# A change to a kernel

A Trainium2 kernel in raw Bass. Each change is traced through the code before it is run; then its result is given, and at the end why.

## The inputs

From the reference program:

~~~python
D_MODEL = 1024
BATCH = 1
SEQ = 2048
DEPTH = 1
DEC_BATCH = 1
DEC_SEQ = 32
PAST_LEN = 512
CHUNK = 64
PAST_CHUNKS = 8
ATT_WINDOW = PAST_CHUNKS * CHUNK
BAND = ATT_WINDOW + CHUNK
MIX_W = D_MODEL
ATT_W = MIX_W // 2
CONV_W = MIX_W - ATT_W
HEAD_DIM = 64
N_HEADS = ATT_W // HEAD_DIM
REL_CLIP = 128
N_REL = 2 * REL_CLIP + 1
CONV_WIDTH = 31
CONV_HIST = CONV_WIDTH - 1
D_FF = -(-8 * D_MODEL // (3 * 256)) * 256
PLE_DIM = 256
IN_COLS = 3 * ATT_W + 2 * CONV_W
EPS = 1e-6
NEG = -1e30
kernel_name = 'hybrid_chunk_attn_conformer_conv_step'
_drawn_inputs = setup_inputs
def setup_inputs(seed: int = 0) -> dict:
    key = jax.random.key(seed)
    ks = jax.random.split(key, 23)
    rows = min(ATT_WINDOW, PAST_LEN)
    def nrm(k, shape, scale):
        return jax.random.normal(k, shape, jnp.float32) * scale
    return {
        'x_prompt': nrm(ks[0], (BATCH, SEQ, D_MODEL), 1.0),
        'x_sample': nrm(ks[1], (DEC_BATCH, DEC_SEQ, D_MODEL), 1.0),
        'p_prompt': nrm(ks[2], (DEPTH, BATCH, SEQ, PLE_DIM), 1.0),
        'p_sample': nrm(ks[3], (DEPTH, DEC_BATCH, DEC_SEQ, PLE_DIM), 1.0),
        'cache_k': nrm(ks[4], (DEPTH, DEC_BATCH, rows, N_HEADS, HEAD_DIM), 1.0),
        'cache_v': nrm(ks[5], (DEPTH, DEC_BATCH, rows, N_HEADS, HEAD_DIM), 0.5),
        'state_conv': nrm(ks[6], (DEPTH, DEC_BATCH, CONV_HIST, CONV_W), 0.5),
        'g_mix': 1.0 + nrm(ks[7], (DEPTH, D_MODEL), 0.02),
        'w_in': nrm(ks[8], (DEPTH, D_MODEL, IN_COLS), D_MODEL ** -0.5),
        'q_gain': 1.0 + nrm(ks[9], (DEPTH, HEAD_DIM), 0.02),
        'k_gain': 1.0 + nrm(ks[10], (DEPTH, HEAD_DIM), 0.02),
        'rel_bias': nrm(ks[11], (DEPTH, N_HEADS, N_REL), 0.1),
        'conv_w': nrm(ks[12], (DEPTH, CONV_WIDTH, CONV_W), CONV_WIDTH ** -0.5),
        'conv_b': nrm(ks[13], (DEPTH, CONV_W), 0.01),
        'conv_ln_g': 1.0 + nrm(ks[14], (DEPTH, CONV_W), 0.02),
        'conv_ln_b': nrm(ks[15], (DEPTH, CONV_W), 0.01),
        'w_out': nrm(ks[16], (DEPTH, MIX_W, D_MODEL), MIX_W ** -0.5),
        'g_ffn': 1.0 + nrm(ks[17], (DEPTH, D_MODEL), 0.02),
        'w_gate_up': nrm(ks[18], (DEPTH, D_MODEL, 2 * D_FF), D_MODEL ** -0.5),
        'w_down': nrm(ks[19], (DEPTH, D_FF, D_MODEL), D_FF ** -0.5),
        'g_ple': 1.0 + nrm(ks[20], (DEPTH, D_MODEL), 0.02),
        'w_ple_gate': nrm(ks[21], (DEPTH, D_MODEL, D_MODEL), D_MODEL ** -0.5),
        'w_ple_proj': nrm(ks[22], (DEPTH, PLE_DIM, D_MODEL), PLE_DIM ** -0.5),
    }
def setup_inputs(seed=0):
    import zlib
    import numpy as np
    out = dict(_drawn_inputs(seed))
    spreads = {}
    factors = {'q_gain': 31.469,
     'rel_bias': 8.0,
     'conv_b': 7.398,
     'conv_ln_g': 6.148,
     'conv_ln_b': 25.997,
     'g_ffn': 4.444,
     'g_ple': 64.0}
    for name, (base, spread) in spreads.items():
        noise = np.random.default_rng([zlib.crc32(name.encode()), seed]).standard_normal(out[name].shape)
        drawn = base * np.exp(spread * noise) if base else spread * noise
        out[name] = __import__('jax').numpy.asarray(drawn.astype(out[name].dtype))
    for name, factor in factors.items():
        out[name] = (out[name] * factor).astype(out[name].dtype)
    return out
~~~

## The kernel

This version passes the check below. Parts that the changes do not touch are left out, as marked.

~~~python
from contextlib import ExitStack
import concourse.bass as bass
from concourse import mybir
F32 = mybir.dt.float32
F32R = mybir.dt.float32r
ACT = mybir.ActivationFunctionType
ALU = mybir.AluOpType
AX = mybir.AxisListType
P = 128
D = 1024
SEQ, DEC = 2048, 32
NT = SEQ + DEC
NB = 5
N = NT // NB
KD = D // P
AW = 512
CT = AW // P
HEADS, HD = 8, 64
CHUNK, PAST = 64, 512
# ... lines 20 to 26 left out
TG = 104
NG = N // TG
# ... lines 29 to 31 left out
CW = 32
NCH = N // CW
BW = 5 * P
EXT = 767
def build(nc, t):
    with ExitStack() as ctx:
        def sb(name, shape, dt=F32, until=None):
            return (until or ctx).enter_context(nc.sbuf_tensor(name, shape, dt))
        def dram(name, shape, dt):
            return nc.dram_tensor(name, shape, dt, kind="Internal").ap()
        c = {
            "vec": sb("vec", [P, NVEC]), "ones": sb("ones", [P, P]), "ident": sb("ident", [P, P]),
            "eps": sb("eps", [P, 1]), "gq8": sb("gq8", [P, 1]),
            "gw": sb("gw", [P, CT, NCH, HIST + CW]),
# ... lines 46 to 54 stand in the diff
        with ExitStack() as middle:
            c["bias"] = sb("bias", [P, HEADS, BW], until=middle)
# ... lines 57 to 63 left out
def gw_load(sp, t, gw, w, ch, arrived):
    rows = t["o_g"].rearrange("(c p) n -> p c n", p=P)
    at = w * N + ch * CW if ch < NCH - 1 else w * N + ((w >> 2) * HIST + ch * CW)
# ... lines 67 to 101 left out
    mm = None
# ... lines 103 to 112 left out
        self.lo = ctx.enter_context(nc.sbuf_tensor(f"{tag}w_lo", [P, 2, kmax, P], F32R))
# ... lines 114 to 117 left out
    def load(self, sp, src, slot, kts):
        sp.dma_start(self.raw[:, slot, 0:kts, :].rearrange("p k c -> p (k c)"), src).then_inc(self.loaded[slot], 16)
    def high(self, act, v, pair, slot, kts):
        act.wait_ge(self.loaded[slot], pair * 16 + 16)
        act.wait_ge(self.used, v + 1)
        self.nc.scalar.activation(self.hi[:, slot, 0:kts, :], self.raw[:, slot, 0:kts, :],
                                  ACT.Copy).then_inc(self.hi_done, 1)
    def low(self, pool, v, slot, kts):
        pool.wait_ge(self.hi_done, v + 1)
        self.nc.gpsimd.tensor_tensor(self.lo[:, slot, 0:kts, :], self.raw[:, slot, 0:kts, :],
                                     self.hi[:, slot, 0:kts, :].bitcast(F32), ALU.subtract).then_inc(self.lo_done, 1)
def wrapped(b):
    return (b + 1) % NB
def project(nc, t, c, s):
    NU = 20
    QK, VU, GU = 8, 8, 12
    FIN = 10
    with ExitStack() as ctx:
        def sb(name, shape, dt=F32):
            return ctx.enter_context(nc.sbuf_tensor("a_" + name, shape, dt))
        def ps(name, shape):
            return ctx.enter_context(nc.psum_tensor("a_" + name, shape, F32))
        def sem(name):
            return ctx.enter_context(nc.semaphore("a_" + name))
# ... lines 142 to 153 left out
        zn = sb("zn", [P, 2, N])
# ... lines 155 to 161 stand in the diff
        room = c["gw"][:, :, :, :].rearrange("p c a b -> p (c a b)")
        cr, crh, crl = room[:, 0:CQ], room[:, CQ:2 * CQ].bitcast(F32R), room[:, 2 * CQ:3 * CQ].bitcast(F32R)
        zero = sb("zero", [P, CT, HIST])
        acc = ps("acc", [P, 2, 512])
        ps_rs = ps("ps_rs", [P, 512])
        ps_ss = ps("ps_ss", [P, 512])
        ps_bc = ps("ps_bc", [P, 2, 512])
        ps_vt = ps("ps_vt", [P, 2, 512])
# ... lines 170 to 175 left out
        v_tr, v_out, vh_out, vl_out = sem("v_tr"), sem("v_out"), sem("vh_out"), sem("vl_out")
        sig_out, glu_out = sem("sig_out"), sem("glu_out")
        st_qk = [sem("st_q"), sem("st_k")]
        st_v = sem("st_v")
# ... lines 180 to 191 left out
        def _(sp):
# ... lines 193 to 201 left out
            sp.dma_start(c["bias"][:, :, :], bass.AP(ext.tensor, P - 1, [[EXT - 1, P], [P * EXT, HEADS], [1, BW]])).then_inc(c["bias_in"], 16)
            sp.dma_start(t["o_ck"], t["ck_rows"]).then_inc(passed, 16)
            sp.dma_start(t["o_cv"], t["cv_rows"]).then_inc(passed, 16)
# ... lines 205 to 214 stand in the diff
                    if i == 2:
                        sp.wait_ge(x_hi, b * KD + KD)
                        sp.wait_ge(x_lo, b * KD + KD)
                        sp.dma_start(x[:, :, :].rearrange("p k n -> p (k n)"),
                                     t["x"][bass.ds(wrapped(b) * P, P), :]).then_inc(x_in, 16)
# ... lines 220 to 224 left out
                    if i == 9:
                        sp.wait_ge(cr_lo, b + 2)
                        for dst, src in ((s["ch"], crh), (s["cl"], crl)):
                            sp.dma_start(dst[:, bass.ds((b % 4) * CQ, CQ)], src.bitcast(F32)).then_inc(st_cr, 16)
                    if FIN <= i < FIN + QK:
                        j = i - FIN
# ... lines 231 to 244 stand in the diff
                        m = (i - GU) // 2
                        sp.wait_ge(glu_out, b * CT + (m + 2))
                        rows, cut = slice(m * P, (m + 1) * P), N - DEC
                        sp.dma_start(t["o_g"][rows, bass.ds(b * N + HIST, cut)],
                                     glu[:, m % 2, 0:cut]).then_inc(st_glu[m % 2], 16)
                        sp.dma_start(t["o_g"][rows, bass.ds(b * N + (b >> 2) * HIST + (HIST + cut), DEC)],
# ... lines 251 to 263 stand in the diff
                act.wait_ge(x_in, n_in)
                nc.scalar.activation(xsq[:, :, :], x[:, :, :], ACT.Square).then_inc(x_sq, 1)
            def split_x(k):
                nc.scalar.activation(uh[:, k, :], x[:, k, :], ACT.Identity,
                                     scale=vec[:, V_GMIX + k:V_GMIX + k + 1]).then_inc(x_hi, 1)
            def sqrt_rs(n):
                act.wait_ge(rs_mm, n)
                nc.scalar.activation(sd[:, :], ps_rs[:, 0:N], ACT.Sqrt, scale=1.0 / D,
                                     bias=c["eps"][:, :]).then_inc(rs_sd, 1)
# ... lines 273 to 281 left out
            with act.Fori(0, NB) as b:
                for i in range(NU):
# ... lines 284 to 305 left out
                    if i == QK:
                        act.wait_ge(ss_mm, b * QK + QK)
                        nc.scalar.activation(sd16[:, :], ps_ss[0:16, 0:N], ACT.Sqrt, scale=1.0 / HD,
                                             bias=c["eps"][0:16, :]).then_inc(ss_sd, 1)
                        sqrt_rs(b + 2)
                    if i == QK + 1:
                        act.wait_ge(ss_r, b + 1)
                        nc.scalar.activation(r16h[:, :], r16[:, :], ACT.Copy).then_inc(r_hi, 1)
# ... lines 314 to 323 stand in the diff
                        act.wait_ge(zn_out, b * QK + (j + 1))
                        nc.scalar.activation(znh[:, q, :], zn[:, q, :], ACT.Copy).then_inc(znh_out, 1)
# ... lines 326 to 338 left out
        def _(dve):
# ... lines 340 to 359 left out
            with dve.Fori(0, NB) as b:
                for i in range(NU):
# ... lines 362 to 380 left out
                    if i == QK + 1:
                        dve.wait_ge(r_hi, b + 1)
                        nc.vector.tensor_tensor(r16l[:, :], r16[:, :], r16h[:, :].bitcast(F32), ALU.subtract).then_inc(r_lo, 1)
                    if i == 7:
                        dve.wait_ge(cr_hi, b + 1)
                        nc.vector.tensor_tensor(crl, cr, crh.bitcast(F32), ALU.subtract).then_inc(cr_lo, 1)
                    if i == QK:
                        dve.wait_ge(ss_sd, b + 1)
# ... lines 389 to 406 stand in the diff
                        dve.wait_ge(znh_out, b * QK + (j + 1))
                        nc.vector.tensor_tensor(znl[:, q, :], zn[:, q, :], znh[:, q, :].bitcast(F32),
                                                ALU.subtract).then_inc(znl_out, 1)
# ... lines 410 to 417 left out
        def _(pe):
# ... lines 419 to 423 left out
            with pe.Fori(0, NB) as b:
                for i in range(NU):
# ... lines 426 to 450 left out
                    if VU < i <= VU + CT:
# ... lines 452 to 455 left out
                        for g in range(NG):
                            tr = nc.tensor.transpose(ps_vt[0:TG, m % 2, g * P:(g + 1) * P],
                                                     z[:, (i - 1) % 2, g * TG:(g + 1) * TG], c["ident"][:, :])
                        tr.then_inc(v_tr, 1)
                    if FIN <= i < FIN + QK:
# ... lines 461 to 465 left out
                        nc.tensor.matmul(ps_bc[:, j % 2, 0:N], selT[:, j, :], r16l[:, :], start=False,
# ... lines 467 to 474 stand in the diff
        def ps(name, shape):
            return ctx.enter_context(nc.psum_tensor("b_" + name, shape, F32))
# ... lines 477 to 525 stand in the diff
            whole = [(a, P, 0, 2 * PQ) for a in range(lo1, 5)]
            return whole + [(a, P, 0, PQ) for a in range(lo, lo1)] + [(5, P, PQ, PQ)]
        def parts(u):
# ... lines 529 to 604 stand in the diff
            pool.wait_ge(gw_in, 16 * NCH)
            n = 0
            for ct in range(CT):
                yc = y[:, ct, :].rearrange("p (a b) -> p a b", b=CW)
                w0 = V_CW + ct * TAPS
                nc.gpsimd.tensor_scalar(yc, gw[:, ct, :, 0:CW], vec[:, w0:w0 + 1],
                                        vec[:, V_CB + ct:V_CB + ct + 1], ALU.mult, ALU.add).then_inc(cv_step, 1)
            for k in range(1, TAPS):
                for ct in range(CT):
# ... lines 614 to 617 left out
                    nc.gpsimd.tensor_scalar(tc, gw[:, ct, :, k:k + CW], vec[:, wk:wk + 1], 0.0,
                                            ALU.mult, ALU.add).then_inc(cv_step, 1)
                    pool.wait_ge(cv_step, CT + 2 * n + 1)
                    nc.gpsimd.tensor_tensor(yc, yc, tc, ALU.add).then_inc(cv_step, 1)
                    n += 1
        @block.vector
        def _(dve):
# ... lines 625 to 790 stand in the diff
    GU = [OU, OU + HU]
    DU = [g + 2 * HF for g in GU]
    E0 = OU + 2 * HU
    NU = E0 + KD
# ... lines 795 to 797 left out
    with ExitStack() as ctx:
        def sb(name, shape, dt=F32):
            return ctx.enter_context(nc.sbuf_tensor("c_" + name, shape, dt))
        def ps(name, shape):
            return ctx.enter_context(nc.psum_tensor("c_" + name, shape, F32))
        def sem(name):
            return ctx.enter_context(nc.semaphore("c_" + name))
        ring = WeightRing(nc, ctx, "c_", HF)
        h = sb("h", [P, KD, N])
        mh, ml = (sb(n, [P, KD, N], F32R) for n in ("mh", "ml"))
        uh, ul = (sb(n, [P, KD, N], F32R) for n in ("uh", "ul"))
        hh, hl = (sb(n, [P, HF, N], F32R) for n in ("hh", "hl"))
# ... lines 810 to 828 left out
        stored = [sem("stored0"), sem("stored1")]
# ... lines 830 to 854 left out
        def phases(eng, b, step, fstep, cut=0, peel=0, first=0):
# ... lines 856 to 1219 left out
    part = [wi[AW * i:AW * (i + 1)] for i in range(5)]
# ... lines 1221 to 1256 left out
    heads = (1, 1, PAST, HEADS, HD)
# ... lines 1258 to 1261 left out
~~~

## The check

Each version is built for the chip and then run in the instruction-level simulator with its race detector on. The run must end, and the outputs must be finite and agree with the reference within bounds. A version can fail by a data race, a semaphore race, a deadlock, NaN or inf, wrong values, a read of memory that it has not written, or a refusal by the build. The simulator fills memory that was never written with NaN and refuses most reads of bytes that still belong to an earlier tile.

## Change 1, to the kernel above

~~~diff
--- before.py
+++ after.py
@@ -46,9 +46,9 @@
             "y": sb("y", [P, CT, N]),
         }
         s = {
-            "qh": dram("qh_d", (AW, NT), F32), "ql": dram("ql_d", (AW, NT), F32),
+            "q2": dram("q2_d", (HEADS * P, NT), F32),
             "kh": dram("kh_d", (AW, NT), F32), "kl": dram("kl_d", (AW, NT), F32),
-            "vh": dram("vh_d", (NT, AW), F32), "vl": dram("vl_d", (NT, AW), F32),
+            "v2": dram("v2_d", (NT, HEADS * P), F32),
             "mh": dram("mh_d", (AW, NT), F32), "ml": dram("ml_d", (AW, NT), F32),
             "ch": dram("ch_d", (P, 2 * CT * PAST), F32), "cl": dram("cl_d", (P, 2 * CT * PAST), F32),
         }
@@ -155,7 +155,7 @@
         znh, znl = sb("znh", [P, 2, N], F32R), sb("znl", [P, 2, N], F32R)
         z = sb("z", [P, 2, N])
         vt = sb("vt", [TG, NG, AW])
-        vh, vl = sb("vh", [TG, NG, AW], F32R), sb("vl", [TG, NG, AW], F32R)
+        v2 = sb("v2", [TG, NG, HEADS, 2, HD], F32R)
         sig = sb("sig", [P, N])
         glu = sb("glu", [P, 2, N])
         CQ = CT * PAST // 2
@@ -205,10 +205,10 @@
             sp.dma_start(t["o_g"][:, HIST + SEQ:HIST + SEQ + HIST], t["state"]).then_inc(passed, 16)
             sp.wait_ge(zeroed, 1)
             sp.dma_start(t["o_g"].rearrange("(c p) n -> p c n", p=P)[:, :, 0:HIST], zero[:, :, :]).then_inc(passed, 16)
-            sp.sem_inc(st_v, 48)
+            sp.sem_inc(st_v, 32)
             sp.sem_inc(st_cr, 32)
             for q in range(2):
-                sp.sem_inc(st_qk[q], (32, 48)[q])
+                sp.sem_inc(st_qk[q], (64, 48)[q])
                 sp.sem_inc(st_glu[q], 32)
             with sp.Fori(0, NB) as b:
                 for i in range(NU):
@@ -231,14 +231,20 @@
                         m, q = j // 2, j % 2
                         rows = slice(m * P, (m + 1) * P)
                         sp.wait_ge(znl_out, b * QK + (j + 1))
-                        sp.dma_start(s["qk"[q] + "h"][rows, bass.ds(b * N, N)], znh[:, q, :].bitcast(F32)).then_inc(st_qk[q], 16)
-                        sp.dma_start(s["qk"[q] + "l"][rows, bass.ds(b * N, N)], znl[:, q, :].bitcast(F32)).then_inc(st_qk[q], 16)
+                        if q == 0:
+                            for hh in range(2):
+                                for part, src in ((0, znh), (HD, znl)):
+                                    r0 = (2 * m + hh) * P + part
+                                    sp.dma_start(s["q2"][r0:r0 + HD, bass.ds(b * N, N)],
+                                                 src[hh * HD:(hh + 1) * HD, q, :].bitcast(F32)).then_inc(st_qk[q], 16)
                         if q:
+                            sp.dma_start(s["kh"][rows, bass.ds(b * N, N)], znh[:, q, :].bitcast(F32)).then_inc(st_qk[q], 16)
+                            sp.dma_start(s["kl"][rows, bass.ds(b * N, N)], znl[:, q, :].bitcast(F32)).then_inc(st_qk[q], 16)
                             sp.dma_start(t["o_k"][rows, bass.ds(b * N, N)], zn[:, q, :]).then_inc(st_qk[q], 16)
                     if i == VU + CT:
                         sp.wait_ge(vl_out, b * CT + CT)
-                        for dst, src in ((t["o_v"], vt[:, :, :]), (s["vh"], vh[:, :, :].bitcast(F32)),
-                                         (s["vl"], vl[:, :, :].bitcast(F32))):
+                        for dst, src in ((t["o_v"], vt[:, :, :]),
+                                         (s["v2"], v2[:, :, :, :, :].rearrange("p g h x d -> p g (h x d)").bitcast(F32))):
                             sp.dma_start(dst[bass.ds(b * N, N), :].rearrange("(g p) d -> p g d", p=TG),
                                          src).then_inc(st_v, 16)
                     if i > GU and i % 2:
@@ -251,13 +257,13 @@
                                      glu[:, m % 2, cut:N]).then_inc(st_glu[m % 2], 16)
             for q in range(2):
                 sp.wait_ge(ring.loaded[q], 16 * (NU * NB // 2 + 2))
-                sp.wait_ge(st_qk[q], (32, 48)[q] * (1 + NB * CT))
+                sp.wait_ge(st_qk[q], (64, 48)[q] * (1 + NB * CT))
                 sp.wait_ge(st_glu[q], 32 * (1 + 2 * NB))
             sp.wait_ge(x_in, 16 * NB)
             sp.wait_ge(cr_in, 16 * NB)
             sp.wait_ge(st_cr, 32 * (NB + 1))
             sp.wait_ge(passed, 16 * 4)
-            sp.wait_ge(st_v, 48 * (NB + 1))
+            sp.wait_ge(st_v, 32 * (NB + 1))
         @block.scalar
         def _(act):
             def square_x(n_in):
@@ -314,10 +320,9 @@
                     if VU < i <= VU + CT:
                         m = i - 1 - VU
                         act.wait_ge(v_tr, b * CT + (m + 1))
-                        act.wait_ge(st_v, b * 48 + 48)
-                        nc.scalar.activation(vh[:, :, m * P:(m + 1) * P],
-                                             ps_vt[0:TG, m % 2, :].rearrange("p (g d) -> p g d", g=NG),
-                                             ACT.Copy).then_inc(vh_out, 1)
+                        act.wait_ge(st_v, b * 32 + 32)
+                        tr = ps_vt[0:TG, m % 2, :].rearrange("p (g h d) -> p g h d", g=NG, h=2)
+                        nc.scalar.activation(v2[:, :, 2 * m:2 * m + 2, 0, :], tr, ACT.Copy).then_inc(vh_out, 1)
                     if FIN <= i < FIN + QK:
                         j = i - FIN
                         q = j % 2
@@ -389,18 +394,18 @@
                         nc.vector.reciprocal(r16[:, :], sd16[:, :]).then_inc(ss_r, 1)
                     if VU < i <= VU + CT:
                         m = i - 1 - VU
-                        cols = slice(m * P, (m + 1) * P)
                         tr = ps_vt[0:TG, m % 2, :].rearrange("p (g d) -> p g d", g=NG)
+                        heads = slice(2 * m, 2 * m + 2)
                         dve.wait_ge(vh_out, b * CT + (m + 1))
-                        nc.vector.tensor_copy(vt[:, :, cols], tr).then_inc(v_out, 1)
-                        nc.vector.tensor_tensor(vl[:, :, cols], tr, vh[:, :, cols].bitcast(F32),
-                                                ALU.subtract).then_inc(vl_out, 1)
+                        nc.vector.tensor_copy(vt[:, :, m * P:(m + 1) * P], tr).then_inc(v_out, 1)
+                        nc.vector.tensor_tensor(v2[:, :, heads, 1, :], tr.rearrange("p g (h d) -> p g h d", h=2),
+                                                v2[:, :, heads, 0, :].bitcast(F32), ALU.subtract).then_inc(vl_out, 1)
                     if FIN <= i < FIN + QK:
                         j = i - FIN
                         q = j % 2
                         gain = vec[:, V_GK:V_GK + 1] if q else c["gq8"][:, :]
                         dve.wait_ge(bc_mm, b * QK + (j + 1))
-                        dve.wait_ge(st_qk[q], (b * CT + (j // 2 + 1)) * (32, 48)[q])
+                        dve.wait_ge(st_qk[q], (b * CT + (j // 2 + 1)) * (64, 48)[q])
                         nc.vector.scalar_tensor_tensor(zn[:, q, :], zqk[:, j, :], gain, ps_bc[:, q, 0:N],
                                                        ALU.mult, ALU.mult).then_inc(zn_out, 1)
                         dve.wait_ge(zn_out, b * QK + (j + 1))
@@ -467,8 +472,8 @@
                                          stop=True).then_inc(bc_mm, 1)
 def attend(nc, t, c, s):
     PQ, GT, WIN, PW = P, 6, 6 * P, BW
-    UG = 2 * HEADS
-    HP = HEADS // 2
+    NS, NR = 3, 6
+    NI = 9 * HEADS
     with ExitStack() as ctx:
         def sb(name, shape, dt=F32):
             return ctx.enter_context(nc.sbuf_tensor("b_" + name, shape, dt))
@@ -477,49 +482,46 @@
         def sem(name):
             return ctx.enter_context(nc.semaphore("b_" + name))
         bias, bias_in = c["bias"], c["bias_in"]
-        qh, ql = (sb(n, [P, HP, 2 * PQ], F32R) for n in ("qh", "ql"))
-        kh, kl = (sb(n, [P, 2, HP, WIN], F32R) for n in ("kh", "kl"))
-        vh, vl = (sb(n, [P, 2, GT, AW], F32R) for n in ("vh", "vl"))
+        q2 = sb("q2", [P, NS, 2 * PQ], F32R)
+        kh2, kl2 = (sb(n, [P, NS, WIN], F32R) for n in ("kh2", "kl2"))
+        v2 = sb("v2", [P, NS, GT, P], F32R)
         pr = sb("pr", [P, 3, PW])
-        nmx, rsum, rinv = sb("nmx", [P, 3]), sb("rsum", [P, 3]), sb("rinv", [P, 3])
-        pth, ptl = (sb(n, [P, 2, GT, 2, 2 * PQ], F32R) for n in ("pth", "ptl"))
-        ath, atl = (sb(n, [P, 2, 2 * PQ], F32R) for n in ("ath", "atl"))
+        nmx, rsum, rinv = sb("nmx", [P, 3]), sb("rsum", [P, 3]), sb("rinv", [P, NR, HD])
+        pth, ptl = (sb(n, [P, 2, GT, 2 * PQ], F32R) for n in ("pth", "ptl"))
+        vlow, osum, att = (sb(n, [HD, 2, 2 * PQ]) for n in ("vlow", "osum", "att"))
+        ath, atl = (sb(n, [HD, 2, 2 * PQ], F32R) for n in ("ath", "atl"))
         tmp = sb("tmp", [P, N])
         ps_s = ps("ps_s", [P, 2, 2, 512])
         ps_t = ps("ps_t", [P, 2, 512])
-        ps_o = ps("ps_o", [P, 2, 2, 2 * PQ])
+        ps_o = ps("ps_o", [P, 2, 512])
         masked, gw_in = sem("masked"), sem("gw_in")
-        win_in = [sem("win_in0"), sem("win_in1")]
-        q_in = [sem(f"q_in{hp}") for hp in range(HP)]
-        sc_turn, q_turn = sem("sc_turn"), sem("q_turn")
-        qk_done, sc_done, ex_done, rinv_done, pn_done, tr_done = (sem(n) for n in (
-            "qk_done", "sc_done", "ex_done", "rinv_done", "pn_done", "tr_done"))
-        pth_done, ptl_done, pv_done, ath_done, atl_done = (sem(n) for n in (
-            "pth_done", "ptl_done", "pv_done", "ath_done", "atl_done"))
+        item_in = [sem(f"item_in{k}") for k in range(NS)]
+        qk_done, sc_done, ex_done, rinv_done, tr_done = (sem(n) for n in (
+            "qk_done", "sc_done", "ex_done", "rinv_done", "tr_done"))
+        pth_done, ptl_done, pv_done = sem("pth_done"), sem("ptl_done"), sem("pv_done")
+        vlow_done, osum_done, att_done, ath_done, atl_done = (sem(n) for n in (
+            "vlow_done", "osum_done", "att_done", "ath_done", "atl_done"))
         stored = [sem("stored0"), sem("stored1")]
         cv_step = sem("cv_step")
-        def pair(j, first):
-            return {"q0": j * PQ, "j": j, "mq": PQ, "tile0": first, "keys": [P] * (j + 5 - first),
-                    "bias0": (first - j) * P}
-        FIRST = [{"g": g, "slot": g % 2, "pairs": [pair(j, 4 - 2 * g) for j in range(2)]} for g in range(2)]
-        SAMPLE = {"g": 8, "slot": 0,
-                  "pairs": [{"q0": 0, "j": 0, "mq": DEC, "tile0": 0, "keys": [P] * 4 + [DEC], "bias0": 0}]}
-        def inner(it):
-            return [{"g": it * 2 + (2 + k), "slot": k, "pairs": [pair(j, j) for j in range(2)]} for k in range(2)]
-        def sections(eng, run):
-            run(FIRST, 0, 0, 0)
-            with eng.Fori(0, 3) as it:
-                run(inner(it), it * (2 * UG) + 2 * UG, it * (2 * HP) + 2 * HP, it * 2 + 2)
-            run([SAMPLE], 8 * UG, 8 * HP, 8)
-        def units(groups):
-            return [{**p, "slot": g["slot"], "hp": hp, "hh": hh, "g": g["g"], "group": k, "w": sum(p["keys"]),
-                     "quad": k * HP + hp}
-                    for k, g in enumerate(groups) for hp in range(HP) for p in g["pairs"] for hh in range(2)]
-        def out_at(us, i):
-            per = 4 if us[0]["mq"] == P else 2
-            return i // per - 1 + 1 if i % per == per - 1 and i // per >= 1 else 0
-        def products(g):
-            ps_ = g["pairs"]
+        def item(n):
+            g, h = divmod(n, HEADS)
+            if g == 8:
+                return {"n": n, "g": g, "h": h, "first": 0, "wd": DEC,
+                        "pairs": [{"j": 0, "mq": DEC, "tile0": 0, "keys": [P] * 4 + [DEC], "bias0": 0}]}
+            first = max(0, 4 - 2 * g)
+            pairs = []
+            for j in range(2):
+                lo = max(first, j)
+                pairs.append({"j": j, "mq": PQ, "tile0": lo, "keys": [P] * (j + 5 - lo), "bias0": (lo - j) * P})
+            return {"n": n, "g": g, "h": h, "first": first, "wd": 2 * PQ, "pairs": pairs}
+        items = [item(n) for n in range(NI)]
+        us = [{**p, "n": it["n"], "h": it["h"], "q0": p["j"] * PQ, "w": sum(p["keys"]),
+               "last": p is it["pairs"][-1]} for it in items for p in it["pairs"]]
+        NU = len(us)
+        unit0 = [min(i for i, u in enumerate(us) if u["n"] == n) for n in range(NI)]
+        per = [len(it["pairs"]) for it in items]
+        def products(it):
+            ps_ = it["pairs"]
             if len(ps_) == 1:
                 return [(k, wd, 0, DEC) for k, wd in enumerate(ps_[0]["keys"])]
             lo, lo1 = ps_[0]["tile0"], ps_[1]["tile0"]
@@ -529,76 +531,68 @@
             n = len(u["keys"])
             return [(0, range(min(n, 3)), 1 if n > 3 else 2)] + ([(1, range(3, n), 1)] if n > 3 else [])
         def pieces(u, part, tiles):
-            mq, q0 = u["mq"], u["q0"]
+            mq, q0, sl = u["mq"], u["q0"], u["n"] % 2
             full, a = sum(u["keys"][k] == P for k in tiles), u["tile0"] + tiles[0]
             flat = ps_t[:, part, 0:full * P].rearrange("p (t q) -> p t q", q=P)[:, :, 0:mq]
-            out = [(flat, lambda tl: tl[:, u["quad"] % 2, a:a + full, u["hh"], q0:q0 + mq])]
+            out = [(flat, lambda tl: tl[:, sl, a:a + full, q0:q0 + mq])]
             if full < len(tiles):
                 k = u["keys"][-1]
                 out.append((ps_t[0:k, part, full * P:full * P + mq],
-                            lambda tl: tl[0:k, u["quad"] % 2, a + full, u["hh"], q0:q0 + mq]))
+                            lambda tl: tl[0:k, sl, a + full, q0:q0 + mq]))
             return out
-        def rows(d):
-            return d.rearrange("(c p) n -> p c n", p=P)
         block = ctx.enter_context(nc.Block())
         @block.sync
         def _(sp):
-            def load_window(g):
-                sl, at = g["slot"], g["g"]
-                short = (2 - at) * 2 * PQ if isinstance(at, int) and at < 2 else 0
-                k0 = at * (2 * PQ) - (PAST - short)
-                for dst, src in ((kh, "kh"), (kl, "kl")):
-                    sp.dma_start(dst[:, sl, :, short:WIN].bitcast(F32),
-                                 rows(s[src])[:, :, bass.ds(k0, WIN - short)]).then_inc(win_in[sl], 16)
-                for dst, src in ((vh, "vh"), (vl, "vl")):
-                    sp.dma_start(dst[:, sl, short // P:GT, :].bitcast(F32),
-                                 s[src][bass.ds(k0, WIN - short), :].rearrange("(t p) d -> p t d", p=P)).then_inc(win_in[sl], 16)
-            def load_q(n, c0, width):
-                for hp in range(HP):
-                    if not (isinstance(n, int) and n == 0):
-                        sp.wait_ge(qk_done, n * UG + 4 * (hp + 1) - UG)
-                        sp.sem_inc(q_turn, 1)
-                    for dst, src in ((qh, "qh"), (ql, "ql")):
-                        sp.dma_start(dst[:, hp, 0:width].bitcast(F32),
-                                     s[src][hp * P:(hp + 1) * P, bass.ds(c0, width)]).then_inc(q_in[hp], 16)
-            def store_group(n, c0, width):
-                for hp in range(HP):
-                    sp.wait_ge(atl_done, n * HP + (hp + 1))
-                    for dst, src in ((s["mh"], ath), (s["ml"], atl)):
-                        sp.dma_start(dst[hp * P:(hp + 1) * P, c0], src[:, hp % 2, 0:width].bitcast(F32)).then_inc(stored[hp % 2], 16)
-            G = 2 * PQ
-            load_q(0, 0, G)
-            load_window(FIRST[0])
-            load_window(FIRST[1])
+            def load(n):
+                it = items[n]
+                g, h, sl, got = it["g"], it["h"], n % NS, item_in[n % NS]
+                c0 = min(g, 8) * 2 * PQ
+                sp.dma_start(q2[:, sl, 0:it["wd"]].bitcast(F32),
+                             s["q2"][h * P:(h + 1) * P, c0:c0 + it["wd"]]).then_inc(got, 16)
+                hd = slice(h * HD, (h + 1) * HD)
+                if g < 8:
+                    short = it["first"] * P
+                    k0 = c0 - PAST + short
+                    for half in range(2):
+                        rows = slice(half * HD, (half + 1) * HD)
+                        for dst, src in ((kh2, s["kh"]), (kl2, s["kl"])):
+                            sp.dma_start(dst[rows, sl, short:WIN].bitcast(F32),
+                                         src[hd, k0:k0 + WIN - short]).then_inc(got, 16)
+                    sp.dma_start(v2[:, sl, it["first"]:GT, :].bitcast(F32),
+                                 s["v2"][k0:k0 + WIN - short, h * P:(h + 1) * P].rearrange(
+                                     "(t p) d -> p t d", p=P)).then_inc(got, 16)
+                else:
+                    hp, hh = divmod(h, 2)
+                    old = slice(hh * HD, (hh + 1) * HD)
+                    for half in range(2):
+                        rows = slice(half * HD, (half + 1) * HD)
+                        for dst, src, cache in ((kh2, s["kh"], s["ch"]), (kl2, s["kl"], s["cl"])):
+                            sp.dma_start(dst[rows, sl, PAST:PAST + DEC].bitcast(F32),
+                                         src[hd, SEQ:NT]).then_inc(got, 16)
+                            sp.dma_start(dst[rows, sl, 0:PAST].bitcast(F32),
+                                         cache[old, hp * PAST:(hp + 1) * PAST]).then_inc(got, 16)
+                    sp.dma_start(v2[0:DEC, sl, 4, :].bitcast(F32), s["v2"][SEQ:NT, h * P:(h + 1) * P]).then_inc(got, 16)
+                    for part, cache in ((0, s["ch"]), (1, s["cl"])):
+                        sp.dma_start(v2[:, sl, 0:4, part * HD:(part + 1) * HD].bitcast(F32),
+                                     cache[:, CT * PAST:].rearrange("p (c n) -> p c n", c=CT)[:, :, hd]).then_inc(got, 16)
+            def store(n):
+                it = items[n]
+                c0 = it["g"] * 2 * PQ
+                sp.wait_ge(atl_done, n + 1)
+                for dst, src in ((s["mh"], ath), (s["ml"], atl)):
+                    sp.dma_start(dst[it["h"] * HD:(it["h"] + 1) * HD, c0:c0 + it["wd"]],
+                                 src[:, n % 2, 0:it["wd"]].bitcast(F32)).then_inc(stored[n % 2], 16)
+            for n in range(NS):
+                load(n)
             for ch in range(NCH):
                 gw_load(sp, t, c["gw"], 0, ch, gw_in)
+            for n in range(NI):
+                if n + NS < NI:
+                    sp.wait_ge(pv_done, n + 1)
+                    load(n + NS)
+                store(n)
             for q in range(2):
-                sp.sem_inc(stored[q], 32)
-            def group(n, last):
-                load_q(n + 1, SEQ if last else (n + 1) * G, DEC if last else G)
-                store_group(n, bass.ds(n * G, G), G)
-                sp.wait_ge(pv_done, n * HP + HP)
-            for k in range(2):
-                group(k, False)
-                load_window({"g": 2 + k, "slot": k})
-            with sp.Fori(0, 2) as it:
-                for k in range(2):
-                    group(it * 2 + (2 + k), False)
-                    load_window({"g": it * 2 + (4 + k), "slot": k})
-            group(6, False)
-            new = bass.ds(SEQ, DEC)
-            for dst, name in ((kh, "kh"), (kl, "kl")):
-                sp.dma_start(dst[:, 0, :, PAST:PAST + DEC].bitcast(F32), rows(s[name])[:, :, new]).then_inc(win_in[0], 16)
-                sp.dma_start(dst[:, 0, :, 0:PAST].bitcast(F32),
-                             s["c" + name[1]][:, 0:CT * PAST].rearrange("p (c n) -> p c n", c=HP)).then_inc(win_in[0], 16)
-            for dst, name in ((vh, "vh"), (vl, "vl")):
-                sp.dma_start(dst[0:DEC, 0, 4, :].bitcast(F32), s[name][new, :]).then_inc(win_in[0], 16)
-                sp.dma_start(dst[:, 0, 0:4, :].bitcast(F32),
-                             s["c" + name[1]][:, CT * PAST:].rearrange("p (c n) -> p c n", c=HP)).then_inc(win_in[0], 16)
-            group(7, True)
-            store_group(8, bass.ds(SEQ, DEC), DEC)
-            for q in range(2):
-                sp.wait_ge(stored[q], 32 * (1 + 9 * HP // 2))
+                sp.wait_ge(stored[q], 32 * (NI // 2))
         @block.gpsimd
         def _(pool):
             y, gw, vec = c["y"], c["gw"], c["vec"]
@@ -625,166 +619,180 @@
             dve.wait_ge(bias_in, 16)
             nc.vector.memset(bias[0:CHUNK, :, PW - CHUNK:PW], NEG).then_inc(masked, 1)
             nc.vector.memset(bias[CHUNK:P, :, 0:CHUNK], NEG).then_inc(masked, 1)
-            def run(groups, n0, k0, g0):
-                us = units(groups)
-                last_of = {u["quad"]: i for i, u in enumerate(us)}
-                def scores(i):
-                    u = us[i]
-                    mq, h, half = u["mq"], 2 * u["hp"] + u["hh"], u["w"] // 2
-                    dve.wait_ge(masked, 2)
-                    dve.wait_ge(qk_done, n0 + (i + 1))
-                    if i >= 3:
-                        dve.wait_ge(tr_done, n0 * 2 + 2 * (i - 2))
-                    dve.sem_inc(sc_turn, 1)
-                    nc.vector.tensor_tensor_reduce(
-                        out=pr[0:mq, i % 3, 0:2 * half].rearrange("p (a b) -> p a b", a=2),
-                        in0=ps_s[0:mq, i % 2, :, 0:half],
-                        in1=bias[0:mq, h, u["bias0"]:u["bias0"] + 2 * half].rearrange("p (a b) -> p a b", a=2),
-                        scale=-1.0, scalar=3e38, op0=ALU.add, op1=ALU.min,
-                        accum_out=nmx[0:mq, i % 3:i % 3 + 1]).then_inc(sc_done, 1)
-                def normalise(i):
-                    u = us[i]
-                    mq, w, q = u["mq"], u["w"], i % 3
-                    dve.wait_ge(ex_done, n0 + (i + 1))
-                    if i >= 3:
-                        dve.wait_ge(pn_done, n0 + (i - 2))
-                    nc.vector.reciprocal(rinv[0:mq, q:q + 1], rsum[0:mq, q:q + 1]).then_inc(rinv_done, 1)
-                    dve.wait_ge(rinv_done, n0 + (i + 1))
-                    nc.vector.tensor_scalar(pr[0:mq, q, 0:w], pr[0:mq, q, 0:w], rinv[0:mq, q:q + 1], None,
-                                            ALU.mult).then_inc(pn_done, 1)
-                def low(i, which):
-                    for part, tiles, steps in parts(us[i]):
-                        if part == which:
-                            dve.wait_ge(pth_done, n0 * 2 + (2 * i + part + 1))
-                            for src, dst in pieces(us[i], part, tiles):
-                                last = nc.vector.tensor_tensor(dst(ptl), src, dst(pth).bitcast(F32), ALU.subtract)
-                            last.then_inc(ptl_done, steps)
-                def out_low(k):
-                    u = us[last_of[k]]
-                    wd = 2 * PQ if u["mq"] == P else DEC
-                    dve.wait_ge(ath_done, k0 + (k + 1))
-                    for hh in range(2):
-                        part = slice(HD * hh, HD * hh + HD)
-                        last = nc.vector.tensor_tensor(atl[part, k % 2, 0:wd], ps_o[part, k % 2, hh, 0:wd],
-                                                       ath[part, k % 2, 0:wd].bitcast(F32), ALU.subtract)
-                    last.then_inc(atl_done, 1)
-                for i in range(3):
-                    scores(i)
-                normalise(0)
-                for i in range(len(us)):
-                    low(i, 0)
-                    if i + 1 < len(us):
-                        normalise(i + 1)
-                    low(i, 1)
-                    if i + 3 < len(us):
-                        scores(i + 3)
-                    if out_at(us, i):
-                        out_low(out_at(us, i) - 1)
-                out_low(us[-1]["quad"])
-            sections(dve, run)
+            def scores(i):
+                u = us[i]
+                mq, h, half = u["mq"], u["h"], u["w"] // 2
+                dve.wait_ge(masked, 2)
+                dve.wait_ge(qk_done, i + 1)
+                if i >= 3:
+                    dve.wait_ge(tr_done, 2 * (i - 2))
+                nc.vector.tensor_tensor_reduce(
+                    out=pr[0:mq, i % 3, 0:2 * half].rearrange("p (a b) -> p a b", a=2),
+                    in0=ps_s[0:mq, i % 2, :, 0:half],
+                    in1=bias[0:mq, h, u["bias0"]:u["bias0"] + 2 * half].rearrange("p (a b) -> p a b", a=2),
+                    scale=-1.0, scalar=3e38, op0=ALU.add, op1=ALU.min,
+                    accum_out=nmx[0:mq, i % 3:i % 3 + 1]).then_inc(sc_done, 1)
+            def inverse(i):
+                u = us[i]
+                mq = u["mq"]
+                dve.wait_ge(ex_done, i + 1)
+                if i >= NR:
+                    dve.wait_ge(pv_done, us[i - NR]["n"] + 1)
+                nc.vector.reciprocal(rinv[0:mq, i % NR, :],
+                                     rsum[0:mq, i % 3:i % 3 + 1].broadcast_to([mq, HD])).then_inc(rinv_done, 1)
+            def low(i, which):
+                for part, tiles, steps in parts(us[i]):
+                    if part == which:
+                        dve.wait_ge(pth_done, 2 * i + part + 1)
+                        for src, dst in pieces(us[i], part, tiles):
+                            last = nc.vector.tensor_tensor(dst(ptl), src, dst(pth).bitcast(F32), ALU.subtract)
+                        last.then_inc(ptl_done, steps)
+            def out_sum(n):
+                wd, q = items[n]["wd"], n % 2
+                dve.wait_ge(vlow_done, n + 1)
+                nc.vector.tensor_tensor(osum[:, q, 0:wd], ps_o[0:HD, q, 0:wd], vlow[:, q, 0:wd], ALU.add).then_inc(osum_done, 1)
+            def out_scale(n):
+                wd, q = items[n]["wd"], n % 2
+                dve.wait_ge(osum_done, n + 1)
+                nc.vector.tensor_tensor(att[:, q, 0:wd], osum[:, q, 0:wd], ps_o[0:HD, q, 2 * PQ:2 * PQ + wd],
+                                        ALU.mult).then_inc(att_done, 1)
+            def out_low(n):
+                wd, q = items[n]["wd"], n % 2
+                dve.wait_ge(ath_done, n + 1)
+                nc.vector.tensor_tensor(atl[:, q, 0:wd], att[:, q, 0:wd], ath[:, q, 0:wd].bitcast(F32),
+                                        ALU.subtract).then_inc(atl_done, 1)
+            for i in range(2):
+                scores(i)
+            scores(2)
+            inverse(0)
+            for i in range(NU):
+                n = us[i]["n"]
+                low(i, 0)
+                if i + 1 < NU:
+                    inverse(i + 1)
+                low(i, 1)
+                if i + 3 < NU:
+                    scores(i + 3)
+                if i == unit0[n] and n >= 2:
+                    out_sum(n - 2)
+                    out_scale(n - 2)
+                if us[i]["last"] and n >= 2:
+                    out_low(n - 2)
+            for n in (NI - 2, NI - 1):
+                out_sum(n)
+                out_scale(n)
+                out_low(n)
         @block.scalar
         def _(act):
-            def run(groups, n0, k0, g0):
-                us = units(groups)
-                last_of = {u["quad"]: i for i, u in enumerate(us)}
-                def exp(i):
-                    u = us[i]
-                    mq, w, q = u["mq"], u["w"], i % 3
-                    act.wait_ge(sc_done, n0 + (i + 1))
-                    nc.scalar.activation(pr[0:mq, q, 0:w], pr[0:mq, q, 0:w], ACT.Exp, scale=-1.0,
-                                         bias=nmx[0:mq, q:q + 1], accum_out=rsum[0:mq, q:q + 1]).then_inc(ex_done, 1)
-                def high(i):
-                    u = us[i]
-                    if u["quad"] >= 2:
-                        act.wait_ge(pv_done, k0 + (u["quad"] - 1))
-                    for part, tiles, steps in parts(u):
-                        act.wait_ge(tr_done, n0 * 2 + (2 * i + part + 1))
-                        for src, dst in pieces(u, part, tiles):
-                            last = nc.scalar.activation(dst(pth), src, ACT.Copy)
-                        last.then_inc(pth_done, steps)
-                def out_high(k):
-                    u = us[last_of[k]]
-                    wd = 2 * PQ if u["mq"] == P else DEC
-                    act.wait_ge(pv_done, k0 + (k + 1))
-                    act.wait_ge(stored[k % 2], g0 * 64 + 32 * (k // 2 + 1))
-                    for hh in range(2):
-                        part = slice(HD * hh, HD * hh + HD)
-                        last = nc.scalar.activation(ath[part, k % 2, 0:wd], ps_o[part, k % 2, hh, 0:wd], ACT.Copy)
-                    last.then_inc(ath_done, 1)
-                for i in range(2):
-                    exp(i)
-                for i in range(len(us)):
-                    high(i)
-                    if i + 2 < len(us):
-                        exp(i + 2)
-                    if out_at(us, i):
-                        out_high(out_at(us, i) - 1)
-                out_high(us[-1]["quad"])
-            sections(act, run)
+            def exp(i):
+                u = us[i]
+                mq, w, q = u["mq"], u["w"], i % 3
+                act.wait_ge(sc_done, i + 1)
+                if i >= 3:
+                    act.wait_ge(rinv_done, i - 2)
+                nc.scalar.activation(pr[0:mq, q, 0:w], pr[0:mq, q, 0:w], ACT.Exp, scale=-1.0,
+                                     bias=nmx[0:mq, q:q + 1], accum_out=rsum[0:mq, q:q + 1]).then_inc(ex_done, 1)
+            def high(i):
+                u = us[i]
+                if u["n"] >= 2:
+                    act.wait_ge(pv_done, u["n"] - 1)
+                for part, tiles, steps in parts(u):
+                    act.wait_ge(tr_done, 2 * i + part + 1)
+                    for src, dst in pieces(u, part, tiles):
+                        last = nc.scalar.activation(dst(pth), src, ACT.Copy)
+                    last.then_inc(pth_done, steps)
+            def out_part(n):
+                wd, q = items[n]["wd"], n % 2
+                act.wait_ge(pv_done, n + 1)
+                if n >= 2:
+                    act.wait_ge(osum_done, n - 1)
+                nc.scalar.activation(vlow[:, q, 0:wd], ps_o[HD:P, q, 0:wd], ACT.Copy).then_inc(vlow_done, 1)
+            def out_high(n):
+                wd, q = items[n]["wd"], n % 2
+                act.wait_ge(att_done, n + 1)
+                if n >= 2:
+                    act.wait_ge(stored[q], 32 * (n // 2))
+                nc.scalar.activation(ath[:, q, 0:wd], att[:, q, 0:wd], ACT.Copy).then_inc(ath_done, 1)
+            for i in range(2):
+                exp(i)
+            for i in range(NU):
+                n = us[i]["n"]
+                high(i)
+                if i + 2 < NU:
+                    exp(i + 2)
+                if i == unit0[n] and n >= 2:
+                    out_part(n - 2)
+                if us[i]["last"] and n >= 2:
+                    out_high(n - 2)
+            for n in (NI - 2, NI - 1):
+                out_part(n)
+                out_high(n)
         @block.tensor
         def _(pe):
-            def run(groups, n0, k0, g0):
-                us = units(groups)
-                per = len(us) // (HP * len(groups))
-                def scores(i):
-                    u = us[i]
-                    part, ct = slice(HD * u["hh"], HD * u["hh"] + HD), u["hp"]
-                    mq, sl, q0, at = u["mq"], u["slot"], u["q0"], u["tile0"] * P
-                    if i == 0 or us[i - 1]["group"] != u["group"]:
-                        got = 64 * 4 + 16 * 8 if mq != P else u["g"] * 32 + (64 - 32 * sl)
-                        pe.wait_ge(win_in[sl], got)
-                    if u["hh"] == 0 and u["j"] == 0:
-                        pe.wait_ge(q_in[ct], u["g"] * 32 + 32)
-                    if i >= 2:
-                        pe.wait_ge(sc_done, n0 + (i - 1))
-                    half = u["w"] // 2
-                    for a in range(2):
-                        keys = slice(at + a * half, at + (a + 1) * half)
-                        for j, (qt, kt) in enumerate(((qh, kh), (qh, kl), (ql, kh))):
-                            mm = nc.tensor.matmul(ps_s[0:mq, i % 2, a, 0:half], qt[part, ct, q0:q0 + mq],
-                                                  kt[part, sl, ct, keys], start=j == 0, stop=j == 2)
-                    mm.then_inc(qk_done, 1)
-                def transposes(i):
-                    u = us[i]
-                    mq = u["mq"]
-                    pe.wait_ge(pn_done, n0 + (i + 1))
-                    for part, tiles, steps in parts(u):
-                        if i >= 1:
-                            pe.wait_ge(ptl_done, n0 * 2 + (2 * i + part - 1))
-                        for at, k in enumerate(tiles):
-                            wd = u["keys"][k]
-                            mm = nc.tensor.transpose(ps_t[0:wd, part, at * P:at * P + mq],
-                                                     pr[0:mq, i % 3, k * P:k * P + wd], c["ident"][0:mq, 0:mq])
-                        mm.then_inc(tr_done, steps)
-                def values(k, part):
-                    u = us[k * per]
-                    todo = products(groups[u["group"]])
-                    n = len(todo)
-                    if part == 0:
-                        pe.wait_ge(ptl_done, n0 * 2 + 2 * per * (k + 1))
-                        if k >= 2:
-                            pe.wait_ge(atl_done, k0 + (k - 1))
-                    mm = None
-                    for x in range(n * part // per, n * (part + 1) // per):
-                        a, wd, q0, nq = todo[x]
-                        for j, (pt, vt) in enumerate(((pth, vh), (ptl, vh), (pth, vl))):
-                            mm = nc.tensor.matmul(ps_o[:, k % 2, :, q0:q0 + nq],
-                                                  vt[0:wd, u["slot"], a, u["hp"] * P:(u["hp"] + 1) * P],
-                                                  pt[0:wd, k % 2, a, :, q0:q0 + nq],
-                                                  start=x == 0 and j == 0, stop=x == n - 1 and j == 2)
-                    if part == per - 1:
-                        mm.then_inc(pv_done, 1)
-                for i in range(3):
-                    scores(i)
-                for i in range(len(us)):
-                    transposes(i)
-                    if i + 3 < len(us):
-                        scores(i + 3)
-                    if i >= per:
-                        values(i // per - 1, i % per)
-                for part in range(per):
-                    values(us[-1]["quad"], part)
-            sections(pe, run)
+            def scores(i):
+                u = us[i]
+                mq, sl, q0, at = u["mq"], u["n"] % NS, u["q0"], u["tile0"] * P
+                if i == unit0[u["n"]]:
+                    n = u["n"]
+                    full = sum(1 for k in range(sl, n + 1, NS) if k < 8 * HEADS)
+                    pe.wait_ge(item_in[sl], 96 * full + 192 * (n // NS + 1 - full))
+                if i >= 2:
+                    pe.wait_ge(sc_done, i - 1)
+                half = u["w"] // 2
+                for a in range(2):
+                    keys = slice(at + a * half, at + (a + 1) * half)
+                    nc.tensor.matmul(ps_s[0:mq, i % 2, a, 0:half], q2[:, sl, q0:q0 + mq], kh2[:, sl, keys],
+                                     start=True, stop=False)
+                    mm = nc.tensor.matmul(ps_s[0:mq, i % 2, a, 0:half], q2[:, sl, q0:q0 + mq], kl2[:, sl, keys],
+                                          start=False, stop=True)
+                mm.then_inc(qk_done, 1)
+            def transposes(i):
+                u = us[i]
+                mq = u["mq"]
+                pe.wait_ge(ex_done, i + 1)
+                for part, tiles, steps in parts(u):
+                    if i >= 1:
+                        pe.wait_ge(ptl_done, 2 * i + part - 1)
+                    for at, k in enumerate(tiles):
+                        wd = u["keys"][k]
+                        mm = nc.tensor.transpose(ps_t[0:wd, part, at * P:at * P + mq],
+                                                 pr[0:mq, i % 3, k * P:k * P + wd], c["ident"][0:mq, 0:mq])
+                    mm.then_inc(tr_done, steps)
+            def values(n, part):
+                it = items[n]
+                todo = products(it)
+                count, q, sl = len(todo), n % 2, n % NS
+                if part == 0:
+                    pe.wait_ge(rinv_done, unit0[n] + per[n])
+                    if n >= 2:
+                        pe.wait_ge(att_done, n - 1)
+                    for p in it["pairs"]:
+                        mq = p["mq"]
+                        nc.tensor.transpose(ps_o[0:HD, q, 2 * PQ + p["j"] * PQ:2 * PQ + p["j"] * PQ + mq],
+                                            rinv[0:mq, (unit0[n] + p["j"]) % NR, :], c["ident"][0:mq, 0:mq])
+                    pe.wait_ge(ptl_done, 2 * (unit0[n] + per[n]))
+                for x in range(count * part // per[n], count * (part + 1) // per[n]):
+                    a, wd, q0, nq = todo[x]
+                    for j, pt in enumerate((pth, ptl)):
+                        mm = nc.tensor.matmul(ps_o[:, q, q0:q0 + nq], v2[0:wd, sl, a, :], pt[0:wd, q, a, q0:q0 + nq],
+                                              start=x == 0 and j == 0, stop=x == count - 1 and j == 1)
+                if part == per[n] - 1:
+                    mm.then_inc(pv_done, 1)
+            for i in range(3):
+                scores(i)
+            for i in range(NU):
+                n = us[i]["n"]
+                transposes(i)
+                if i + 3 < NU:
+                    scores(i + 3)
+                if n:
+                    if per[n] == per[n - 1]:
+                        values(n - 1, us[i]["j"])
+                    else:
+                        for part in range(per[n - 1]):
+                            values(n - 1, part)
+            for part in range(per[NI - 1]):
+                values(NI - 1, part)
 def finish(nc, t, c, s):
     OU, HF = 8, KF // 2
     HU = 2 * HF + KD
~~~

### Trace

1. The diff, hunk by hunk:
 - DRAM scratch: `qh`, `ql`, `vh`, `vl` go; `q2` (1024, NT) and `v2` (NT, 1024) come.
 - `project` SBUF: one `v2` [TG, NG, 8, 2, 64] replaces `vh` and `vl`.
 - `project` sync: primes `st_v` 32 and `st_qk` (64, 48); stores q as four half-tile DMAs and v as two; final waits follow.
 - `project` scalar and vector: the v split writes `v2[..., 0, :]` and `v2[..., 1, :]`; waits use the new constants.
 - `attend` set-up: three-slot `q2`, `kh2`, `kl2`, `v2`; `rinv` [P, 6, 64]; `vlow`, `osum`, `att`, `ath`, `atl`; `ps_o` [P, 2, 512]; `item_in` semaphores; a flat list of items and units.
 - `attend` sync: `load(n)`, `store(n)`, gated by `pv_done`.
 - `attend` vector, scalar and tensor: fully unrolled, with unnormalised transposes and the scale applied at the end.

2. `project` counts. A q store at even j issues 2 x 2 = 4 DMAs, which is 64. A k store issues 3, which is 48. For b=0, j=0 the vector wait is (0+1)*64, met by the priming. For j=2 it is 128, met after the first four DMAs. The last, b=4, j=6, is 20*64 = 1280, and the closing wait is 64*21 = 1344. The v store gives 32 per block: the scalar engine waits 32 at b=0, 160 at b=4, and the final wait is 32*6 = 192. All agree.

3. Does the q layout match its reader? `r0 = (2 * m + hh) * P + part` puts head h=2m+hh at rows h*128, high part in 0:64 and low part in 64:128. `load` reads `s["q2"][h * P:(h + 1) * P, ...]`. Every row of the 1024 is written for m 0..3, hh 0..1. The `v2` tile flattens (h x d) to 8*2*64 = 1024 columns, and head h occupies h*128, as the reader's columns do. Both tiles are written under the new names before `project` ends with its waits.

4. Operands of the v split: PSUM source [104, 4, 2, 64] and an F32R output of the same shape. The vector subtract has one PSUM input and one SBUF input, ordered by `vh_out`. The tile takes 4*1024*4 = 16384 bytes, the same as the two it replaces. Nothing wrong there.

5. PSUM in `attend`: `ps_s` 4 banks, `ps_t` 2, `ps_o` 2, together 8. SBUF: `kh2` and `kl2` are 9216 bytes each against 24576 each before, so the phase shrinks.

6. Does the reciprocal transpose in a `ps_o` bank break the accumulation there? The transposes fill columns 256:512 before the first value matmul, whose `start=x == 0 and j == 0` clears bits but not data, as the Trainium skill's PSUM page says. Item 0 (first=4) gives products (4, P, 0, 256) and (5, P, 128, 128), so the first covers all columns that the second adds to. The 1/sum data survives.

7. Sharing of `ps_o` between engines. `values(n, 0)` waits `att_done` >= n-1, that is, item n-2 scaled. Scaling follows `osum_done`, which follows `vlow_done`, which follows `pv_done`. Scalar and vector reads of a bank are in sequence, and the PE's next writes come after both.

8. `pr` and `rsum` slots: `scores(3)` on vector waits `tr_done` 2, so unit 0 has been transposed out of slot 0. `exp(3)` waits `rinv_done` 1 before overwriting `rsum` slot 0. The `rinv` slot of unit 6 waits `pv_done` of item 0. Those accesses are ordered.

9. Loads for a full item: `q2` 16, four k DMAs 64, `v2` 16, total 96. A sample item: 16 + 8*16 + 16 + 32 = 192. Both match the wait `96 * full + 192 * (...)`. For item 3, slot 0, `range(0, 4, 3)` holds 0 and 3, so the PE waits for 192.

10. Can item 3 arrive when the PE asks for it? On sync, items 0, 1, 2 load first. Then at n=0 come `sp.wait_ge(pv_done, n + 1)` and `load(n + NS)`: item 3 is issued only after `pv_done` reaches 1. That increment is attached in `values(0, part)` when `part == per[n] - 1`, part 1 of item 0.

11. PE order by hand. Every item with g < 8 has two units, so `unit0[3]` = 6. The prologue runs `scores(0)`, `(1)`, `(2)`.
 - i=0: transposes(0), scores(3); n=0, no values.
 - i=1: transposes(1), scores(4), which is item 2, preloaded; no values.
 - i=2: transposes(2), scores(5), then n=1, j=0: `values(0, 0)`.
 - i=3: transposes(3), then `scores(6)`, and only after it `values(0, 1)`.
 Inside `scores(6)` the test `i == unit0[u["n"]]` holds, so the PE waits `item_in[0]` >= 192. The semaphore stands at 96 from item 0.

12. Is anything else able to raise either count? `pv_done` is incremented nowhere but in `values`, and `item_in[0]` only by loads of items 0, 3, 6 and so on. `values(0, 0)` does not increment because part 0 is not 1. The wait sits in the PE's own instruction stream ahead of `values(0, 1)`, so the sequencer cannot pass it. Sync waits for `pv_done` 1 and the PE waits for item 3: a closed cycle, independent of timing.

13. Do the earlier PE steps reach that point? `scores(2)` needs `sc_done` 1, `transposes(2)` needs `ex_done` 3, and `values(0, 0)` needs `rinv_done` 2 and `ptl_done` 4. The vector engine runs `inverse(1)` in iteration 0 and `low(1, ...)` in iteration 1. None of these needs `pv_done`: scalar `high` asks for it first at n=2 with value 1, later than unit 3. So the PE arrives at `scores(6)` and stops there. Scalar then stalls at `high(4)` for the same count.

14. Weighing: the store layouts, counts, banks and slot reuse printed here hold, and no race shows before the stall. The three-slot ring is one short for scores running three units ahead with values placed behind them. The cycle of steps 10 to 12 is met on every schedule, at the fourth unit of `attend`. The forecast is a deadlock.

Verdict before the run: it deadlocks (chance of passing: 3 in 100).

### Result

The version deadlocked.

~~~text
DeadlockException: Deadlock detected!
simulate(): machine quiescent with 5 timeline(s) still parked — deadlock:
  Core 0: SP waits for PE, PE waits for SP.
  The program has branches, so an instruction said to be still to come may never run.
  Core 0: SP is stuck at I-1983 (DMACopy, kernel.py:550): b_pv_done (Sem171) is 0 and must be >= 1. PE I-6632 (Matmult, kernel.py:777) would add 1, but comes 6 instructions after I-6626, where PE is stuck; 71 more instructions would add to it.
  Core 0: PE is stuck at I-6626 (EventSemaphore, just before kernel.py:744): b_item_in0 (Sem161) is 96 and must be >= 192. SP I-1983 (DMACopy, kernel.py:550) would add 16, but SP is stuck at it; 149 more instructions would add to it.
  Core 0: DVE is stuck at I-3264 (EventSemaphore, just before kernel.py:629): b_qk_done (Sem164) is 6 and must be >= 7. PE I-6630 (Matmult, kernel.py:746) would add 1, but comes 4 instructions after I-6626, where PE is stuck; 129 more instructions would add to it.
  Core 0: PL is stuck at I-9424 (EventSemaphore, just before kernel.py:127): barrier_Pool_Activation_PE_DVE_SP_gather (Sem96) is 0 and must be >= 4. SP I-9421 (Drain, just before kernel.py:119) would add 1, but comes 608 instructions after I-1983, where SP is stuck; 7 more instructions would add to it.
  Core 0: ACT is stuck at I-5128 (EventSemaphore, just before kernel.py:702): b_pv_done (Sem171) is 0 and must be >= 1. PE I-6632 (Matmult, kernel.py:777) would add 1, but comes 6 instructions after I-6626, where PE is stuck; 71 more instructions would add to it.
~~~

## Trying a fix

Steps 10 to 12 found it: `b_pv_done` 0 against SP's 1, `b_item_in0` 96 against PE's 192. The ring needs depth. Five slots, not four: sample item 66 starts at unit 130, scored in iteration 127 before `values(62, 1)`; four slots would await that value pass.

~~~diff
--- before.py
+++ after.py
@@ -473,5 +473,5 @@
 def attend(nc, t, c, s):
     PQ, GT, WIN, PW = P, 6, 6 * P, BW
-    NS, NR = 3, 6
+    NS, NR = 5, 6
     NI = 9 * HEADS
     with ExitStack() as ctx:
~~~

With five slots, `load(66)` waits for `pv_done` 62, supplied in PE iteration 125. For later one-unit items, the value pass of item n-5 precedes scores of item n, and `store(n - 6)` needs only vector iteration n+60. The `item_in` totals follow `NS`. The four rings take 51200 bytes per partition, below the 106496 of the tiles replaced. The remaining risk is a race or wrong value that the stall hid; none is seen in the printed lines. Chance of passing: 87 in 100.

The patched version passed the check.

The pass confirms that five slots open the cycle, and no second fault shows on the simulator, though the patched version was not run on a chip. The patch cures the fault and keeps the whole change; it costs 20480 more bytes per partition. No run tested four slots, so that five is the least depth rests on the code alone.

## Why change 1 failed

The rule comes from the code: each engine runs its own stream in order, so a refill must not wait for an increment that its reader's program places behind the wait for that refill. Before the change, a section of `attend` held at most two groups for two window slots, and its last `values` calls came before the next section's scores. The hang page of the Trainium skill lists unsatisfiable semaphore waits as a cause of hangs, so a chip would hang too.

The trace in hindsight. The forecast was right. Steps 10 to 12 decided it, and the message also confirms step 13's prediction that scalar stalls at `high(4)` for the same count.

Step 14 is false in "The three-slot ring is one short". Four slots suffice through item 65. The first refill that four slots could not supply is item 66's: `scores(130)` in iteration 127 would need `pv_done` 63, while only 62 is reached before `values(62, 1)`. The ring is two short, 5 being the least by the code.

The counts, the PSUM banks and the `rinv` reuse in steps 2 to 9 recount correctly. The pass of the patched version supports them.

To carry over. When the refill of a prefetch ring waits for an increment by the engine that reads the ring, list that engine's program order around the slot's first reuse and see whether the wait for the refill comes before the increment that frees the slot. Repeat it where items shrink to one unit, since the run-ahead in items grows there.
